# A change to a kernel

A Trainium2 kernel in Tile for eight cores. Each change is traced through the code before it is run; then its result is given, and at the end why.

## The inputs

From the reference program:

~~~python
D_MODEL = 1024
BATCH = 1
SEQ = 512
DEPTH = 2
N_EVEN = (DEPTH + 1) // 2
N_ODD = DEPTH // 2
EPS = 1e-6
S5_WIDTH = D_MODEL // 2
S5_GROUP = 16
S5_GROUPS = S5_WIDTH // S5_GROUP
S5_STATE = 64
DT_MIN = 1e-3
DT_MAX = 1e-1
SWA_HEADS = 8
SWA_HEAD_DIM = 64
SWA_WIDTH = SWA_HEADS * SWA_HEAD_DIM
DILATED_CONFIGS = ((128, 1), (512, 4), (2048, 16))
SWA_BLOCK = 128
ROPE_THETA = 10000.0
EVEN_IN = S5_WIDTH + 3 * SWA_WIDTH
EVEN_MIX = S5_WIDTH + SWA_WIDTH
MLSTM_HEADS = 8
MLSTM_HEAD_DIM = D_MODEL // MLSTM_HEADS
MLSTM_WIDTH = MLSTM_HEADS * MLSTM_HEAD_DIM
MLSTM_CHUNK = 64
CONV_WIDTH = 4
ODD_IN = 4 * MLSTM_WIDTH + 2 * MLSTM_HEADS
MLP_HIDDEN = 4 * D_MODEL
kernel_name = 'hybrid_s5_dilated_swa_mlstm_trunk'
~~~

The reference program's inputs, by name, type and shape, before any split over the cores:

~~~text
x: bfloat16 [1, 512, 1024]
norm_mix_g: bfloat16 [2, 1024]
norm_mlp_g: bfloat16 [2, 1024]
mlp_w1: bfloat16 [2, 1024, 4096]
mlp_w2: bfloat16 [2, 4096, 1024]
ev_w_in: bfloat16 [1, 1024, 2048]
s5_a_re: bfloat16 [1, 32, 64]
s5_a_im: bfloat16 [1, 32, 64]
s5_log_dt: bfloat16 [1, 32]
s5_b_re: bfloat16 [1, 32, 64, 16]
s5_b_im: bfloat16 [1, 32, 64, 16]
s5_c_re: bfloat16 [1, 32, 16, 64]
s5_c_im: bfloat16 [1, 32, 16, 64]
s5_d: bfloat16 [1, 512]
s5_w_glu: bfloat16 [1, 512, 512]
swa_q_g: bfloat16 [1, 64]
swa_k_g: bfloat16 [1, 64]
ev_w_out: bfloat16 [1, 1024, 1024]
od_w_in: bfloat16 [1, 1024, 4112]
od_b_gates: bfloat16 [1, 16]
od_conv_w: bfloat16 [1, 4, 2048]
od_conv_b: bfloat16 [1, 2048]
od_head_g: bfloat16 [1, 1024]
od_w_out: bfloat16 [1, 1024, 1024]
~~~

## The kernel

This version passes the check below. Parts that the changes do not touch are left out, as marked.

~~~python
import math
import numpy as np
import ml_dtypes
import concourse.bass as bass
from concourse import mybir
ALL = ("core_a", "core_b", "hbm")
AF = mybir.ActivationFunctionType
OP = mybir.AluOpType
F32 = mybir.dt.float32
BF = mybir.dt.bfloat16
AX = mybir.AxisListType
GROUPS = [list(range(8))]
EPS = 1e-6
# ... lines 14 to 20 stand in the diff
        "mlp_w2": (None, ALL, None),
        "s5_a_re": (None, ALL, None),
        "s5_a_im": (None, ALL, None),
# ... lines 24 to 32 left out
def _tables():
    ident = np.eye(128)
    p = np.arange(128)[:, None]
    j = np.arange(512)[None, :]
    mult = lambda d: ((d >= 0) & (d <= 128)) * 1.0 + ((d >= 0) & (d % 4 == 0)) * 1.0 + ((d >= 0) & (d % 16 == 0)) * 1.0
    mb = np.where(mult(p - (j - 384)) > 0, 0.0, -1e30)
    f = np.arange(128)[None, :]
    ctr = np.concatenate([mult(128 * (3 - m) + f - p) for m in range(4)], axis=1)
# ... lines 41 to 49 left out
    tb = np.concatenate([ident, rot, blk], axis=1).astype(ml_dtypes.bfloat16)
    tm = np.concatenate([mb, ctr], axis=1).astype(ml_dtypes.bfloat16)
    um = np.where(f < p, 1e30, 0.0)
    idx = np.concatenate([np.arange(9), 8.0 * np.arange(1, 65)])[None, :] * np.ones((128, 1))
    ti = np.concatenate([um, idx], axis=1).astype(np.float32)
    tf = np.concatenate([np.cos(ang), np.sin(ang)], axis=1).astype(np.float32)
    return tb, tm, ti, tf
def kernel(tc, ins, outs):
    nc = tc.nc
    out = outs[0]
    V, S, G, T, SY = nc.vector, nc.scalar, nc.gpsimd, nc.tensor, nc.sync
# ... lines 61 to 66 left out
    with tc.sbuf_pool(name="sb", bufs=1) as sb, tc.psum_pool(name="pp", bufs=1) as pp:
        cnt = [0]
        PERS = ("ye",)
        cur = [sb]
        def open_pool(name):
# ... lines 72 to 78 stand in the diff
                return sb.tile(shape, dt, name=f"{nm}{cnt[0]}", tag=nm, bufs=SHARED[nm])
            pool = sb if nm in PERS else cur[0]
            return pool.tile(shape, dt, name=f"{nm}{cnt[0]}")
        def ps(shape=(128, 512), dt=F32, tag="ps", bufs=8):
            cnt[0] += 1
            return pp.tile(list(shape), dt, name=f"ps{cnt[0]}", tag=tag, bufs=bufs)
        ev = open_pool("ev")
        xt = st([128, 4, 1024], BF, "xt")
        for t in range(4):
            SY.dma_start(out=xt[:, t, :], in_=ins["x"][0, t * 128:(t + 1) * 128, :])
        tb = sb.tile([128, tbl_b.shape[1]], BF, name="tb")
        S.dma_start(out=tb[:], in_=tb_d[:, :])
        prm = st([16, 128], BF, "prm")
# ... lines 92 to 95 left out
        S.dma_start(out=prma[0:2, :], in_=rows(flat("s5_a_re")))
        S.dma_start(out=prma[2:4, :], in_=rows(flat("s5_a_im")))
        idt = sb.tile([128, tbl_i.shape[1]], F32, name="idt")
        S.dma_start(out=idt[:], in_=ti_d[:, :])
        ldt = st([128, 2], BF, "ldt")
        for g in range(2):
            src = ins["s5_log_dt"][0, :].rearrange("(j g) -> g j", g=2)[g:g + 1, :]
            G.dma_start(out=ldt[g * 64:(g + 1) * 64, :], in_=src.broadcast_to([64, 2]))
        G.dma_start(out=prm[0:16, :], in_=rows(ins["norm_mix_g"][:, :].flatten()))
# ... lines 105 to 110 left out
        G.dma_start(out=prm2[27:28, 0:64], in_=ins["swa_q_g"][0:1, :])
        G.dma_start(out=prm2[27:28, 64:128], in_=ins["swa_k_g"][0:1, :])
        for h in range(2):
            G.dma_start(out=prm2[28:29, h * 64:(h + 1) * 64], in_=ins["s5_d"][0:1, :])
        win = st([128, 8, 256], BF, "win")
# ... lines 116 to 118 left out
        SY.dma_start(out=prm2[0:16, :], in_=rows(ins["norm_mlp_g"][:, :].flatten()))
        SY.dma_start(out=prm2[16:17, :], in_=ins["od_head_g"][0:1, :])
# ... lines 121 to 124 left out
        SY.dma_start(out=tf[:], in_=tf_d[:, :])
        tm = st([128, tbl_m.shape[1]], BF, "tm")
        SY.dma_start(out=tm[:], in_=tm_d[:, :])
        xo = st([64, 1024], BF, "xo")
        SY.dma_start(out=xo[:], in_=ins["x"][0, bass.ds(pid * 64, 64), :])
        ident, rot0, blk64 = tb[:, 0:128], tb[:, 128:256], tb[:, 256:384]
        maskb, ctr = tm[:, 0:512], tm[:, 512:1024].rearrange("p (m f) -> p m f", m=4)
        cosr, sinr = tf[:, 0:512], tf[:, 512:1024]
        um, idx = idt[:, 0:128], idt[:, 128:201]
        DEP = mybir.DependencyInfo(mybir.DependencyClass.Sync, mybir.DependencyReason.DATA)
        chain = []
        def load(o, i, after=None, depth=3):
# ... lines 137 to 148 left out
        def load_w1(l, after):
            w1 = st([128, 8, 512], BF, "w1_")
# ... lines 151 to 153 left out
        def load_w2(l, after):
            w2 = st([128, 4, 1024], BF, "w2_")
# ... lines 156 to 158 left out
        prT = sb.tile([128, 20], F32, name="prT")
# ... lines 160 to 172 left out
        def coll(o, i, **kw):
            with tc.collective(replica_groups=GROUPS, shared_outs=[o], sems=1) as cc:
                (recv,) = cc.sems
                inc = cc.remote_dma_broadcast_einops(o, i, remote_sem=recv, **kw)
                cc.wait_inc(recv, inc, acquire=[o])
# ... lines 178 to 181 left out
        def table(after, name="natural_log_exp_and_others"):
            t = nc.scalar.preload_act_table_set(name)
            if after is not None:
                tc.add_manual_dep(t.ins, after.ins.name, NOSYNC, reason="table order")
            return t
        def rms(xT, power):
            sq = st([128, 8, 64], BF, "sq")
            S.activation(out=sq[:], in_=xT[:], func=AF.Square)
            p = ps((128, 64))
            for k in range(8):
                T.matmul(p[:], ones[:], sq[:, k, :], start=(k == 0), stop=(k == 7))
            ln = st([128, 64], F32, "ln")
            S.activation(out=ln[:], in_=p[:], func=AF.Ln, scale=1.0 / 1024, bias=epsb[:])
            r = st([128, 64], F32, "r")
            S.activation(out=r[:], in_=ln[:], func=AF.Exp, scale=power)
            return r
        def warm(n):
            p = ps()
            for _ in range(n):
                T.matmul(p[:, 0:384], ident, tb[:], start=True, stop=True)
        def bcast(cc, sem, o, i, **kw):
            return cc.remote_dma_broadcast_einops(o, i, remote_sem=sem, **kw)
        def xa_set():
            return [st([128, 8, b - a, 64], BF, f"xa{b - a}") for a, b in PIECES]
        def block(outs_, sems):
            return tc.collective(replica_groups=GROUPS, shared_outs=outs_, sems=sems)
        PAT_X = dict(repeat="R p b f -> S p R b f")
        PAT_Y = dict(rearrange="R p S f -> S p R f")
        def rhs(xa, k):
            for i, (a, b) in enumerate(PIECES):
                if a <= k < b:
                    return xa[i][:, :, k - a, :]
        def v8(p):
            return p.rearrange("p (r f) -> p r f", r=8)
# ... lines 216 to 221 stand in the diff
        V.memset(dd[:], 0.0)
        xaT = st([128, 4, 8, 128], BF, "xaT")
        def cmul(E, orr, oi, a_r, a_i, b_r, b_i, shape, neg_im=False):
            t = [st(shape, F32, "cmg" if E is G else "cm") for _ in range(4)]
# ... lines 226 to 230 left out
            if neg_im:
                E.tensor_add(t[2][:], t[2][:], t[3][:])
                E.tensor_scalar(out=oi, in0=t[2][:], scalar1=-1.0, scalar2=0.0, op0=OP.mult, op1=OP.add)
            else:
                E.tensor_add(oi, t[2][:], t[3][:])
        def x_transpose(t):
            p = ps((128, 8, 128), BF)
            for k in range(8):
                T.transpose(p[:, k, :], xt[:, t, k * 128:(k + 1) * 128], ident)
            return p
        def x_evac(t, p):
            V.tensor_copy(out=xaT[:, t], in_=p[:])
        def gram(t):
            for k in range(8):
                T.matmul(gr[:, t, :], xaT[:, t, k, :], xaT[:, t, k, :], start=(k == 0), stop=(k == 7))
        manual = tc.manual_schedule(engines=MAN)
# ... lines 247 to 253 stand in the diff
        pprm = ps((128, 64), BF)
        T.transpose(pprm[:, 0:4], prma[:], ident[0:4, 0:4])
        x_evac(0, p0)
        V.tensor_copy(out=prT[:, 0:4], in_=pprm[:, 0:4])
        a32 = st([128, 3, 2], F32, "a32")
        V.tensor_copy(out=a32[:, 0:2, :], in_=prT[:, 0:4].rearrange("p (a j) -> p a j", a=2))
# ... lines 260 to 274 stand in the diff
        th = st([128, 2], F32, "th")
        V.scalar_tensor_tensor(out=th[:], in0=a32[:, 1, :], scalar=1.0 / (2 * math.pi), in1=dt[:], op0=OP.mult, op1=OP.mult)
        ex = st([128, 2, 9], F32, "ex")
        for j in range(2):
            S.activation(out=ex[:, j, :], in_=idx[:, 0:9], func=AF.Exp, scale=ar[:, j:j + 1])
        table(None, SIN_SET)
        ph = st([128, 2, 2, 73], F32, "ph")
        for j in range(2):
            V.tensor_scalar(out=ph[:, 0, j, :], in0=idx, scalar1=th[:, j:j + 1], scalar2=None, op0=OP.mult)
        V.tensor_scalar(out=ph[:, 1], in0=ph[:, 0], scalar1=0.25, scalar2=None, op0=OP.add)
        rd = st([128, 2, 2, 73], F32, "rd")
        MAGIC = 12582912.0
        V.tensor_scalar(out=rd[:], in0=ph[:], scalar1=MAGIC, scalar2=MAGIC, op0=OP.add, op1=OP.subtract)
        V.tensor_sub(ph[:], ph[:], rd[:])
# ... lines 289 to 299 stand in the diff
        for h in range(2):
            G.tensor_tensor(out=wuv[:, 4 * h:4 * h + 4], in0=win[:, 4 * h:4 * h + 4, 128:256], in1=gbf0[:, 4 * h:4 * h + 4].unsqueeze(2).broadcast_to([128, 4, 128]), op=OP.mult)
        gram(0)
        gram(1)
        pc = ps((128, 2, 64), BF)
        for i in range(2):
            T.transpose(pc[:, i, :], craw[:, i].rearrange("p a b -> p (a b)"), ident[0:64, 0:64])
# ... lines 307 to 312 stand in the diff
        V.tensor_mul(lp[:, 1], ex[:], sc[:, 0, :, 0:9])
        gram(2)
        gram(3)
        rho = st([128, 2, 2, 64], F32, "rho")
# ... lines 317 to 325 stand in the diff
        k3, k4 = st([128, 2], F32, "k3"), st([128, 2], F32, "k4")
        V.tensor_mul(k1[:], li, a32[:, 1, :])
        V.tensor_mul(k3[:], li, a32[:, 0, :])
        V.tensor_mul(k0[:], lr1[:], a32[:, 0, :])
        V.tensor_mul(k4[:], lr1[:], a32[:, 1, :])
        V.tensor_add(kr[:], k0[:], k1[:])
        V.tensor_sub(ki[:], k3[:], k4[:])
        V.tensor_mul(kr[:], kr[:], k2[:])
        V.tensor_mul(ki[:], ki[:], k2[:])
        bb = st([128, 2, 2, 16], F32, "bb")
        bc2 = lambda a: a.unsqueeze(2).broadcast_to([128, 2, 16])
# ... lines 337 to 344 stand in the diff
            h = slice(g * 64, (g + 1) * 64)
            for j in range(2):
# ... lines 347 to 354 stand in the diff
        for k in range(4):
            m0 = T.matmul(v4(pu[:]), wuv[:, k, :], xaT[:, :, k, :], start=(k == 0), stop=False)
        prb = ps()
        T.matmul(prb[:], on32[:], gm[:].rearrange("p t f -> p (t f)"), start=True, stop=True)
        rb0t = st([128, 512], F32, "rb0t")
# ... lines 360 to 365 stand in the diff
            for k in range(a, b):
                E.scalar_tensor_tensor(out=wlo[:, k], in0=win[:, k, 0:128], scalar=gmix[0][:, k:k + 1], in1=whi[:, k], op0=OP.mult, op1=OP.subtract)
        wst = st([64, 2, 2, 8, 128], BF, "wst")
        uv = st([128, 512], BF, "uv")
        wlo = st([128, 8, 128], BF, "wlo")
        pk = ps()
        pq = ps()
        for k in range(8):
            T.matmul(v4(pq[:]), whi[:, k, :], xaT[:, :, k, :], start=(k == 0), stop=False)
        pws = {}
        V.tensor_mul(uv[:], pu[:], rb0)
        for n, (i, j) in enumerate(((0, 0), (1, 0), (0, 1), (1, 1))):
            pws[i, j] = ps((64, 8, 128), BF)
            for l in range(8):
                T.transpose(pws[i, j][:, l, :], xbd[:, i, j, 7 - l, :], ident)
            if n % 2 == 0:
# ... lines 382 to 388 stand in the diff
        load_wout(wout_e, ins["ev_w_out"][0, :, :], 2, m0)
        w1_0 = load_w1(0, m0)
        w2_0 = load_w2(0, m0)
        pprm2 = ps((128, 64), BF)
        T.transpose(pprm2[:, 0:29], prm2[:], ident[0:29, 0:29])
        V.tensor_copy(out=pr2[:], in_=pprm2[:, 0:29])
        gmlp = [pr2[:, 0:8], pr2[:, 8:16]]
        for i in range(2):
            V.tensor_copy(out=rho[:, i], in_=ex[:, :, 8:9].broadcast_to([128, 2, 64]))
        V.memset(rho[:, :, :, 0:1], 0.0)
        V.tensor_scalar(out=dd[0:64, :], in0=ident[0:64, 0:64], scalar1=pr2[0:64, 28:29], scalar2=None, op0=OP.mult)
        g32 = st([128, 1], F32, "g32")
        V.tensor_copy(out=g32[64:128, :], in_=pr2[64:128, 27:28])
        V.tensor_scalar(out=g32[0:64, :], in0=pr2[0:64, 27:28], scalar1=0.125, scalar2=None, op0=OP.mult)
        cosg = cosr
# ... lines 404 to 409 stand in the diff
            for j in range(2):
                for l in range(8):
                    T.matmul(pvs[:, i, j, :], wst[:, i, j, l, :], u3[0:64, :, l], start=(l == 0), stop=(l == 7))
        for lag in range(8):
            o = pk[0:64, lag * 64:(lag + 1) * 64]
            n = 0
            for i in range(2):
                for j in range(2):
                    n += 1
                    T.matmul(o, xbd[:, i, j, lag, :], clb[:, i, j, 0, :], start=(n == 1), stop=(n == 4 and lag > 0))
            if lag == 0:
                T.matmul(o, dd[:], ident[:, 0:64], start=False, stop=True)
        kall = st([64, 8, 64], BF, "kall")
        S.activation(out=kall[:], in_=pk[0:64].rearrange("p (l c) -> p l c", l=8), func=AF.Copy)
        for k in range(8):
            T.matmul(v4(pq[:]), wlo[:, k, :], xaT[:, :, k, :], start=False, stop=(k == 7))
        pv = ps((128, 4, 128), BF)
        for t in range(4):
            T.transpose(pv[:, t, :], uv[:, t * 128:(t + 1) * 128], ident)
        S.activation(out=va[:, :, 64:128], in_=pv[:, :, 64:128], func=AF.Copy)
        rc = rotc.unsqueeze(1).broadcast_to([128, 2, 2, 64])
        rsn = rots.unsqueeze(1).broadcast_to([128, 2, 2, 64])
        ma, mb_, vm, zz = (st([128, 2, 2, 64], F32, "s5t") for _ in range(4))
# ... lines 433 to 437 left out
        V.tensor_tensor_scan(out=fl(zz[:]), data0=fl(rho[:]), data1=fl(vm[:]), initial=0.0, op0=OP.mult, op1=OP.add)
# ... lines 439 to 447 left out
        S.activation(out=qsq[:], in_=qk[:], func=AF.Square)
        pr = ps()
        T.matmul(pr[:], rotg[:], qk[:], start=True, stop=True)
        pm = ps()
        T.matmul(pm[:], blk64, qsq[:], start=True, stop=True)
        lnq = cur[0].tile([128, 512], F32, name="lnq", tag="f2", bufs=2)
        S.activation(out=lnq[:], in_=pm[:], func=AF.Ln, bias=epsb[:])
        rsq = lnq
        S.activation(out=rsq[:], in_=lnq[:], func=AF.Exp, scale=-0.5)
        t1 = st([128, 512], F32, "t1")
        V.tensor_mul(t1[:], qk[:], cosg)
        py = ps()
# ... lines 460 to 463 left out
        for l in range(8):
            for i in range(2):
                for j in range(2):
                    n += 1
                    T.matmul(py3[:, 1:64, l], clb[:, i, j, l + 1, :], ss[:, i, j, 0:63], start=False, stop=(n == 32), skip_group_check=True)
        t2 = cur[0].tile([128, 512], F32, name="t2", tag="f2", bufs=2)
# ... lines 470 to 475 left out
            V.tensor_mul(qT[:, c], t1[0:64, c], rsq[0:64, c])
            V.tensor_mul(kT[:, c], t1[64:128, c], rsq[64:128, c])
# ... lines 478 to 484 stand in the diff
            kn = (q + 1) * 128
            psc = ps()
            T.matmul(psc[:, 0:kn], qT[:, q * 128:kn], kT[:, 0:kn], start=True, stop=False)
            T.matmul(psc[:, 0:kn], ident, maskb[:, 384 - 128 * q:512], start=False, stop=True)
            V.tensor_reduce(out=negm[:, q:q + 1], in_=psc[:, 0:kn], axis=AX.X, op=OP.max, negate=True)
# ... lines 490 to 537 stand in the diff
        for k in range(8):
            T.transpose(pt0[:, k, :], xo[:, k * 128:(k + 1) * 128], ident[0:64, 0:64])
        warm(4)
        V.tensor_copy(out=x0T[:], in_=pt0[:])
        fold_gain(V, w1_0, gmlp[0])
        manual.__exit__(None, None, None)
        def out_proj(cc, sems, y, yr, w, xT, xa, keep=None):
            n = bcast(cc, sems[0], yr[:], y[:].rearrange("p (s f) -> p s f", s=8), **PAT_Y)
            cc.wait_inc(sems[0], n, acquire=[yr[:]])
            xn = st([128, 8, 64], F32, "xn")
            inc = []
            for i, (a, b) in enumerate(PIECES):
                p = ps((128, b - a, 64))
                for d in range(a, b):
                    for r in range(8):
                        T.matmul(p[:, d - a, :], w[:, r, d * 128:(d + 1) * 128], yr[:, r, :], start=(r == 0), stop=(r == 7))
                xs = st([128, b - a, 64], BF, f"xs{b - a}")
# ... lines 555 to 571 stand in the diff
                        if k + m == 0 and hook:
                            hook(mm)
# ... lines 574 to 587 stand in the diff
                pb = [ps() for _ in range(a, b)]
                if i == 0:
# ... lines 590 to 617 stand in the diff
        od = open_pool("od")
        owin = st([128, 8, 4, 128], BF, "owin")
        wg = st([128, 8, 2], BF, "wg")
        bg = st([128, 1], BF, "bg")
        def load_odd(mm):
            osrc = ins["od_w_in"][0, :, :].rearrange("(k p) c -> p k c", p=128)
            with nc.allow_non_contiguous_dma(reason="gate columns"):
                for i in range(2):
                    load(wg[:, :, i:i + 1], osrc[:, :, bass.ds(pid + 4096 + 8 * i, 1)], mm)
                    load(bg[i * 64:(i + 1) * 64, 0:1], ins["od_b_gates"][0:1, bass.ds(pid + 8 * i, 1)].broadcast_to([64, 1]))
# ... lines 628 to 634 left out
        r1_box = []
        def stat1():
            r1_box.append(rms(x1T, -1.0))
        def odd_constants():
            wgf = st([128, 8, 2], F32, "wgf")
            G.tensor_tensor(out=wgf[:], in0=wg[:], in1=gmix[1].unsqueeze(2).broadcast_to([128, 8, 2]), op=OP.mult)
            G.tensor_copy(out=wgr[:], in_=wgf[:].unsqueeze(3).broadcast_to([128, 8, 2, 64]))
            G.tensor_copy(out=bg32[:], in_=bg[:, 0:1])
            for i in range(2):
                for j in range(4):
                    G.tensor_scalar(out=cdg[:, i, j, :], in0=ident, scalar1=pr2[:, 17 + 5 * i + j:18 + 5 * i + j], scalar2=None, op0=OP.mult)
# ... lines 646 to 652 stand in the diff
        wg2 = wgr[:].rearrange("p k i c -> p k (i c)")
        ws = [wg2, owin[:, :, 0], owin[:, :, 1], owin[:, :, 2], owin[:, :, 3]]
        pj = []
        def inproj(m, a, b):
            for k in range(a, b):
                mm = T.matmul(v8(pj[m][:]), ws[m][:, k, :], rhs(xa2, k), start=(k == 0), stop=(k == 7))
            return mm
        red = {}
        sq2 = st([128, 8, 64], BF, "sq")
        def reduce_mm(rcv, i):
            a, b = PIECES[i]
            red[i] = ps((128, b - a, 64))
            for r in range(8):
                T.matmul(red[i][:], ident, rcv[i][:, r], start=(r == 0), stop=(r == 7))
        def scale_add(i, r1, xT, o):
            a, b = PIECES[i]
            t = st([128, b - a, 64], F32, "tt")
            V.tensor_mul(t[:], red[i][:], r1[:].unsqueeze(1).broadcast_to([128, b - a, 64]))
            V.tensor_add(o[:], t[:], xT[:, a:b, :])
            return t
        def keep_x2(i, t):
# ... lines 674 to 701 stand in the diff
            ln = st([128, 64], F32, "ln")
# ... lines 703 to 728 stand in the diff
        w2_1 = load_w2(1, mo)
        gt = st([128, 512], F32, "gt")
        V.tensor_mul(gt[:], pj[0][:], rb2)
        fa = st([64, 512], F32, "fa")
        S.activation(out=fa[:], in_=gt[64:128, :], func=AF.Abs, bias=bg32[64:128, :])
        S.activation(out=fa[:], in_=fa[:], func=AF.Exp, scale=-1.0)
        S.activation(out=fa[:], in_=fa[:], func=AF.Ln, bias=1.0)
        fm = st([64, 512], F32, "fm")
        V.tensor_scalar(out=fm[:], in0=gt[64:128, :], scalar1=bg32[64:128, :], scalar2=0.0, op0=OP.add, op1=OP.min)
        qps = []
        def qk_scale(i):
            qp = st([128, 515], BF, "qp")
            V.memset(qp[:, 0:3], 0.0)
            V.tensor_mul(qp[:, 3:515], pj[1 + i][:], rb2)
            qps.append(qp)
        def qk_conv(i):
            p = ps()
# ... lines 746 to 748 left out
            S.activation(out=o[:], in_=p[:], func=AF.Silu, bias=cb[i])
# ... lines 750 to 752 left out
        table(None, SIN_SET)
        inproj(3, 0, 3)
        qT_ = qk_conv(0)
# ... lines 756 to 761 stand in the diff
        ig = st([64, 512], F32, "ig")
        V.scalar_tensor_tensor(out=ig[:], in0=gt[0:64, :], scalar=bg32[0:64, :], in1=Fc[:], op0=OP.add, op1=OP.subtract)
        Mx = st([128, 512], F32, "Mx")
        V.tensor_tensor_scan(out=Mx[0:64], data0=ig[:], data1=ig[:], initial=0.0, op0=OP.max, op1=OP.max)
        pac = ps((128, 4))
# ... lines 767 to 787 stand in the diff
            S.activation(out=Dt[s][:, 128:512 - 128 * s], in_=Mx[:, 128 * (s + 1):512], func=AF.Exp, scale=-1.0, bias=acol[:, s:s + 1])
        for s in range(4):
            S.activation(out=Dt[s][:, 0:128], in_=Md[:, s, :], func=AF.Exp, scale=-1.0, bias=acol[:, s:s + 1])
        pss = []
        for s in range(4):
# ... lines 793 to 800 stand in the diff
            w = 512 - 128 * s
# ... lines 802 to 808 stand in the diff
        S.activation(out=em[:], in_=fmx[:], func=AF.Exp, scale=-2.0, bias=lneps[:])
        S.activation(out=og[:], in_=og[:], func=AF.Exp, scale=-1.0)
        ddn = st([128, 512], F32, "ddn")
        nsq = st([128, 512], BF, "nsq")
        tot = st([128, 512], F32, "tot")
        pms = ps()
        for s in range(4):
            w = 512 - 128 * s
            T.matmul(pn[:, s * 128:512], v2[:, s, :], pts[s][:, 0:w], start=(s == 0), stop=(s == 3), skip_group_check=True)
            T.matmul(pd[:, s * 128:512], ones[:], pts[s][:, 0:w], start=(s == 0), stop=(s == 3), skip_group_check=True)
        y2 = st([128, 512], BF, "ye")
        HV = (slice(0, 256), slice(256, 512))
# ... lines 821 to 829 stand in the diff
        for c in HV:
            V.scalar_tensor_tensor(out=og[:, c], in0=pn[:, c], scalar=pr2[:, 16:17], in1=og[:, c], op0=OP.mult, op1=OP.mult)
        for c in HV:
            V.tensor_mul(y2[:, c], og[:, c], tot[:, c])
        warm(6)
        fold_gain(V, w1_1, gmlp[1])
        od.__exit__(None, None, None)
# ... lines 837 to 858 stand in the diff
            scale_add(i, r3_box[0], x3T, xs)
            p = ps((64, b - a, 128), BF)
            for d in range(b - a):
                T.transpose(p[:, d, :], xs[:, d, :], ident)
            xf = st([64, b - a, 128], BF, f"xf{b - a}")
# ... lines 864 to 881 stand in the diff
~~~

## The check

Each version is built for the chip and then run in the instruction-level simulator with its race detector on. The run must end, and the outputs must be finite and agree with the reference within bounds. A version can fail by a data race, a semaphore race, a deadlock, NaN or inf, wrong values, a read of memory that it has not written, or a refusal by the build. The simulator fills memory that was never written with NaN and refuses most reads of bytes that still belong to an earlier tile. Tile gives a tile its slot at its first write; tiles of one tag take their slots in the order in which the code first writes them, while other ready work may be reordered; a deadlock over slots is found when the kernel is built.

## Change 1, to the kernel above

~~~diff
--- before.py
+++ after.py
@@ -14,7 +14,8 @@
 TWO_PI = 6.283185
 SIN_SET = "silu_and_others"
 GELU_SET = "gelu_apprx_tanh_and_others"
-PIECES = ((0, 3), (3, 6), (6, 8))
+PIECES = ((0, 2), (2, 4), (4, 6), (6, 8))
+NP = len(PIECES)
 def input_shard_spec():
     return {
         "mlp_w1": (None, None, ALL),
@@ -72,7 +73,7 @@
             guard = tc.sbuf_pool(name=name, bufs=1, reuse_waits="tile")
             cur[0] = guard.__enter__()
             return guard
-        SHARED = {"xa3": 4, "xa2": 2, "snd3": 2, "snd2": 1, "rcv3": 2, "rcv2": 1, "xs3": 4, "xs2": 2, "xf3": 2, "xf2": 1, "yr": 1, "wout": 2, "rl": 2, "h": 4, "tt": 2, "sq": 1, "ln": 1, "r": 4, "xn": 2, "cm": 4, "cmg": 4, "w1_": 1, "w2_": 1}
+        SHARED = {"xa2": 8, "snd2": 3, "rcv2": 4, "xs2": 4, "xf2": 4, "yr": 1, "wout": 2, "rl": 2, "h": 4, "tt": 4, "sq": 1, "ln": 1, "r": 4, "xn": 2, "cm": 4, "cmg": 4, "w1_": 1, "w2_": 1}
         def st(shape, dt=F32, nm="t"):
             cnt[0] += 1
             if nm in SHARED:
@@ -216,6 +217,7 @@
         xbd = st([128, 2, 2, 8, 64], BF, "xbd")
         clb = st([128, 2, 2, 9, 64], BF, "clb")
         V.memset(xbd[:], 0.0)
+        V.memset(clb[:], 0.0)
         va = st([128, 4, 128], BF, "va")
         V.memset(va[:, :, 0:64], 1.0)
         dd = st([128, 64], BF, "dd")
@@ -247,7 +249,7 @@
         manual.__enter__()
         table(None)
         pw0 = ps()
-        for _ in range(34):
+        for _ in range(14):
             T.matmul(pw0[:, 0:128], ones[:], ones[:], start=True, stop=True)
         gr = ps((128, 4, 128))
         p0 = x_transpose(0)
@@ -260,15 +262,15 @@
         V.tensor_copy(out=a32[:, 2, :], in_=ldt[:])
         dt = st([128, 2], F32, "dt")
         S.activation(out=dt[:], in_=a32[:, 2, :], func=AF.Exp)
-        p1 = x_transpose(1)
-        p2 = x_transpose(2)
         gmix = [prT[:, 4:12], prT[:, 12:20]]
         gbf0 = gbf[:, 0, :]
+        p1 = x_transpose(1)
+        pprm1 = ps((128, 64), BF)
+        T.transpose(pprm1[:, 0:16], prm[:], ident[0:16, 0:16])
+        V.tensor_copy(out=prT[:, 4:20], in_=pprm1[:, 0:16])
+        V.tensor_copy(out=gbf0, in_=gmix[0])
+        p2 = x_transpose(2)
         k0, k1, k2, kr, ki = (st([128, 2], F32, "kk") for _ in range(5))
-        V.tensor_mul(k0[:], a32[:, 0, :], a32[:, 0, :])
-        V.tensor_mul(k1[:], a32[:, 1, :], a32[:, 1, :])
-        V.tensor_add(k0[:], k0[:], k1[:])
-        V.reciprocal(out=k2[:], in_=k0[:])
         x_evac(1, p1)
         ar = st([128, 2], F32, "ar")
         V.tensor_mul(ar[:], a32[:, 0, :], dt[:])
@@ -289,11 +291,11 @@
         sc = st([128, 2, 2, 73], F32, "sc")
         S.activation(out=sc[:], in_=ph[:], func=AF.Sin, scale=TWO_PI)
         p3 = x_transpose(3)
-        pprm1 = ps((128, 64), BF)
-        T.transpose(pprm1[:, 0:16], prm[:], ident[0:16, 0:16])
-        V.tensor_copy(out=prT[:, 4:20], in_=pprm1[:, 0:16])
-        V.tensor_copy(out=gbf0, in_=gmix[0])
         x_evac(2, p2)
+        V.tensor_mul(k0[:], a32[:, 0, :], a32[:, 0, :])
+        V.tensor_mul(k1[:], a32[:, 1, :], a32[:, 1, :])
+        V.tensor_add(k0[:], k0[:], k1[:])
+        V.reciprocal(out=k2[:], in_=k0[:])
         S.activation(out=xaT[:, 3], in_=p3[:], func=AF.Copy)
         G.tensor_copy(out=craw[:, :, 1, :], in_=craw[:, :, 0, :])
         wuv = win[:, :, 128:256]
@@ -307,6 +309,7 @@
         cc32 = st([128, 2, 2, 16], F32, "cc32")
         for g in range(2):
             S.activation(out=cc32[g * 64:(g + 1) * 64], in_=pc[g * 64:(g + 1) * 64].rearrange("p i (j g c) -> p i j g c", j=2, g=2)[:, :, :, g, :], func=AF.Copy)
+        whi = st([128, 8, 128], BF, "whi")
         table(None)
         lp = st([128, 2, 2, 9], F32, "lp")
         V.tensor_mul(lp[:, 0], ex[:], sc[:, 1, :, 0:9])
@@ -317,9 +320,10 @@
         rotc, rots = sc[:, 1, :, 9:73], sc[:, 0, :, 9:73]
         lpb = lambda i, a, b: lp[:, i, :, a:b].unsqueeze(3).broadcast_to([128, 2, b - a, 16])
         bbb = lambda i, n: i.unsqueeze(2).broadcast_to([128, 2, n, 16])
-        V.memset(clb[:], 0.0)
         clc = st([128, 2, 2, 9, 16], BF, "clc")
         cmul(G, clc[:, 0], clc[:, 1], lpb(0, 0, 9), lpb(1, 0, 9), bbb(cc32[:, 0], 9), bbb(cc32[:, 1], 9), [128, 2, 9, 16], neg_im=True)
+        gm = cur[0].tile([128, 4, 128], F32, name="gm", tag="f2", bufs=2)
+        V.tensor_tensor(out=gm[:], in0=gr[:], in1=ident.unsqueeze(1).broadcast_to([128, 4, 128]), op=OP.mult)
         lr1 = st([128, 2], F32, "lr1")
         V.tensor_scalar(out=lr1[:], in0=lp[:, 0, :, 1], scalar1=-1.0, scalar2=None, op0=OP.add)
         li = lp[:, 1, :, 1]
@@ -337,8 +341,6 @@
         b32 = st([128, 2, 2, 16], F32, "b32")
         V.tensor_copy(out=b32[:], in_=braw[:])
         cmul(V, bb[:, 0], bb[:, 1], bc2(kr[:]), bc2(ki[:]), b32[:, 0], b32[:, 1], [128, 2, 16])
-        gm = cur[0].tile([128, 4, 128], F32, name="gm", tag="f2", bufs=2)
-        V.tensor_tensor(out=gm[:], in0=gr[:], in1=ident.unsqueeze(1).broadcast_to([128, 4, 128]), op=OP.mult)
         xc = st([128, 2, 2, 8, 16], BF, "xc")
         cmul(V, xc[:, 0], xc[:, 1], lpb(0, 0, 8), lpb(1, 0, 8), bbb(bb[:, 0], 8), bbb(bb[:, 1], 8), [128, 2, 8, 16])
         for g in range(2):
@@ -347,8 +349,7 @@
                 c0 = (2 * j + g) * 16
                 V.tensor_copy(out=xbd[h, :, j, :, c0:c0 + 16], in_=xc[h, :, j])
                 G.tensor_copy(out=clb[h, :, j, :, c0:c0 + 16], in_=clc[h, :, j])
-        whi = st([128, 8, 128], BF, "whi")
-        for k in range(8):
+        for k in range(5):
             S.activation(out=whi[:, k], in_=win[:, k, 0:128], func=AF.Copy, scale=gmix[0][:, k:k + 1])
         v4 = lambda p: p.rearrange("p (t f) -> p t f", t=4)
         pu = ps()
@@ -360,6 +361,8 @@
         S.activation(out=rb0t[:], in_=prb[:], func=AF.Ln, scale=1.0 / 1024, bias=epsb[:])
         S.activation(out=rb0t[:], in_=rb0t[:], func=AF.Exp, scale=-0.5)
         rb0 = rb0t[:]
+        for k in range(5, 8):
+            S.activation(out=whi[:, k], in_=win[:, k, 0:128], func=AF.Copy, scale=gmix[0][:, k:k + 1])
         for k in range(4, 8):
             T.matmul(v4(pu[:]), wuv[:, k, :], xaT[:, :, k, :], start=False, stop=(k == 7))
         def make_wlo(E, a, b):
@@ -382,7 +385,6 @@
                 V.tensor_copy(out=wst[:, i, j], in_=pws[i, j][:])
             else:
                 S.activation(out=wst[:, i, j], in_=pws[i, j][:], func=AF.Copy)
-        make_wlo(V, 0, 8)
         wglu = sb.tile([64, 8, 64], BF, name="wglu")
         load(wglu[:], ins["s5_w_glu"][0, :, :].rearrange("(r p) c -> p r c", p=64), m0)
         wout_e = st([128, 8, 1024], BF, "wout")
@@ -404,6 +406,10 @@
         V.tensor_scalar(out=cosg, in0=cosr, scalar1=g32[:], scalar2=None, op0=OP.mult)
         rotg = st([128, 128], F32, "rotg")
         V.tensor_scalar(out=rotg[:], in0=rot0, scalar1=g32[:], scalar2=None, op0=OP.mult)
+        make_wlo(V, 0, 4)
+        wl32 = cur[0].tile([128, 4, 128], F32, name="wl32", tag="f2", bufs=2)
+        G.tensor_tensor(out=wl32[:], in0=win[:, 4:8, 0:128], in1=gmix[0][:, 4:8].unsqueeze(2).broadcast_to([128, 4, 128]), op=OP.mult)
+        G.tensor_tensor(out=wlo[:, 4:8], in0=wl32[:], in1=whi[:, 4:8], op=OP.subtract)
         u3 = uv[:].rearrange("p (c l) -> p c l", l=8)
         pvs = ps((128, 2, 2, 64))
         for i in range(2):
@@ -478,7 +484,7 @@
         ya = st([64, 512], BF, "ya")
         table(None, GELU_SET)
         S.activation(out=ya[:], in_=py[0:64, :], func=AF.Gelu_apprx_tanh)
-        table(None, "exp_and_others")
+        table(None)
         negm = st([128, 4], F32, "negm")
         pes, pscs = [], []
         def scores(q):
@@ -490,48 +496,57 @@
             pe = st([128, 4, 128], BF, "pe")
             S.activation(out=pe[:, 0:q + 1, :].rearrange("p a b -> p (a b)"), in_=psc[:, 0:kn], func=AF.Exp, bias=negm[:, q:q + 1])
             pes.append(pe)
-        def weigh(q, glu_rs=()):
-            kn = (q + 1) * 128
+        pTs = {}
+        def turn(q):
             ppt = ps((128, 4, 128), BF)
             for k in range(q + 1):
                 T.transpose(ppt[:, k, :], pes[q][:, k, :], ident)
-            pT = cur[0].tile([128, 4, 128], BF, name=f"pT{q}", tag="pT", bufs=3)
-            V.tensor_mul(pT[:, 0:q + 1, :], ppt[:, 0:q + 1, :], ctr[:, 3 - q:4, :])
-            for r in glu_rs:
+            pTs[q] = cur[0].tile([128, 4, 128], BF, name=f"pT{q}", tag="pT", bufs=3)
+            V.tensor_mul(pTs[q][:, 0:q + 1, :], ppt[:, 0:q + 1, :], ctr[:, 3 - q:4, :])
+        def weigh(q):
+            for k in range(q + 1):
+                T.matmul(po[:, q * 128:(q + 1) * 128], va[:, k, :], pTs[q][:, k, :], start=(k == 0), stop=(k == q))
+        def glu(a, b):
+            for r in range(a, b):
                 T.matmul(pz[0:64, :], wglu[:, r, :], yall[:, r, :], start=(r == 0), stop=(r == 7))
-            for k in range(q + 1):
-                T.matmul(po[:, q * 128:kn], va[:, k, :], pT[:, k, :], start=(k == 0), stop=(k == q))
         ye = st([128, 512], BF, "ye")
         rcd = cur[0].tile([128, 512], F32, name="rcd", tag="f2", bufs=2)
         def normalize(a, b):
-            V.reciprocal(out=rcd[64:128, a:b], in_=po[0:64, a:b])
+            S.activation(out=rcd[0:64, a:b], in_=po[0:64, a:b], func=AF.Ln)
+            S.activation(out=rcd[64:128, a:b], in_=rcd[0:64, a:b], func=AF.Exp, scale=-1.0)
             V.tensor_mul(ye[64:128, a:b], po[64:128, a:b], rcd[64:128, a:b])
         scores(0)
         scores(1)
         yall = st([64, 8, 512], BF, "wout")
         yr = st([128, 8, 64], BF, "yr")
         xa1 = xa_set()
-        blk_a = block([yall[:], yr[:]] + [x[:] for x in xa1], 5)
+        blk_a = block([yall[:], yr[:]] + [x[:] for x in xa1], 2 + NP)
         cc = blk_a.__enter__()
         n = bcast(cc, cc.sems[0], yall[:], ya[:], repeat="R p f -> S p R f")
         cc.wait_inc(cc.sems[0], n, acquire=[yall[:]])
         po = ps()
         scores(2)
         scores(3)
+        turn(0)
+        turn(1)
+        pz = ps()
+        glu(0, 1)
         weigh(0)
-        pz = ps()
-        weigh(1, (0,))
-        weigh(2, (1, 2, 3))
+        weigh(1)
+        turn(2)
+        glu(1, 4)
         normalize(0, 256)
-        for r in (4, 5, 6, 7):
-            T.matmul(pz[0:64, :], wglu[:, r, :], yall[:, r, :], start=False, stop=(r == 7))
-        tz = st([64, 512], BF, "tz")
-        S.activation(out=tz[:], in_=pz[0:64, :], func=AF.Tanh, scale=0.5)
-        table(None)
+        turn(3)
+        glu(4, 8)
+        weigh(2)
         weigh(3)
-        V.tensor_scalar(out=tz[:], in0=tz[:], scalar1=0.5, scalar2=0.5, op0=OP.mult, op1=OP.add)
+        tz = st([64, 512], F32, "tz")
+        V.tensor_scalar(out=tz[:], in0=pz[0:64, :], scalar1=-43.0, scalar2=None, op0=OP.max)
+        S.activation(out=tz[:], in_=tz[:], func=AF.Exp, scale=-1.0)
+        S.activation(out=tz[:], in_=tz[:], func=AF.Ln, bias=1.0)
+        normalize(256, 384)
+        S.activation(out=tz[:], in_=tz[:], func=AF.Exp, scale=-1.0)
         V.tensor_mul(ye[0:64, :], tz[:], ya[:])
-        normalize(256, 384)
         normalize(384, 512)
         x0T = sb.tile([128, 8, 64], F32, name="x0T")
         pt0 = ps((128, 8, 64), BF)
@@ -555,17 +570,17 @@
                 V.tensor_add(xs[:], p[:], xT[:, a:b, :])
                 if keep is not None:
                     keep.append(xs)
-                if i == 2:
-                    cc.wait_inc(sems[1], inc[0], acquire=[xa[0][:]])
+                if i >= 2:
+                    cc.wait_inc(sems[i - 1], inc[i - 2], acquire=[xa[i - 2][:]])
                 inc.append(bcast(cc, sems[1 + i], xa[i][:], xs[:], **PAT_X))
                 V.tensor_add(xn[:, a:b, :], p[:], xT[:, a:b, :])
-            for i in (1, 2):
+            for i in (NP - 2, NP - 1):
                 cc.wait_inc(sems[1 + i], inc[i], acquire=[xa[i][:]])
             return xn
-        def mlp(xa, w1, w2, rcvs, cc, hook, before_last, before_w2, mid, tail):
+        def mlp(xa, w1, w2, rcvs, cc, hook, before_last, mid, between, tail):
             sems = cc.sems
             pz = [ps() for _ in range(4)]
-            for a, b in PIECES[:2]:
+            for a, b in PIECES[:-1]:
                 for k in range(a, b):
                     for m in range(4):
                         mm = T.matmul(v8(pz[m][:]), w1[:, k, m * 128:(m + 1) * 128], rhs(xa, k), start=(k == 0), stop=False)
@@ -574,14 +589,13 @@
             before_last()
             hs = []
             for m in range(4):
-                for k in range(*PIECES[2]):
+                for k in range(*PIECES[-1]):
                     T.matmul(v8(pz[m][:]), w1[:, k, m * 128:(m + 1) * 128], rhs(xa, k), start=False, stop=(k == 7))
                 rl = st([128, 512], F32, "rl")
                 S.activation(out=rl[:], in_=pz[m][:], func=AF.Relu)
                 h = st([128, 512], BF, "h")
                 V.tensor_mul(h[:], pz[m][:], rl[:])
                 hs.append(h)
-            before_w2()
             def w2_piece(i):
                 a, b = PIECES[i]
                 snd = st([128, 8, b - a, 64], BF, f"snd{b - a}")
@@ -590,28 +604,31 @@
                     for m in range(4):
                         for d in range(a, b):
                             T.matmul(pb[d - a][:], w2[:, m, d * 128:(d + 1) * 128], hs[m][:], start=(m == 0), stop=(m == 3))
-                else:
-                    for d in range(a, b):
+                for d in range(a, b):
+                    if i > 0:
                         for m in range(4):
                             T.matmul(pb[d - a][:], w2[:, m, d * 128:(d + 1) * 128], hs[m][:], start=(m == 0), stop=(m == 3))
-                for d in range(a, b):
-                    if d % 2 == 0:
+                    if d == 7:
+                        S.activation(out=snd[:, 0:4, 1, :], in_=v8(pb[1][:])[:, 0:4], func=AF.Copy)
+                        V.tensor_copy(out=snd[:, 4:8, 1, :], in_=v8(pb[1][:])[:, 4:8])
+                    elif d % 2 == 0:
                         S.activation(out=snd[:, :, d - a, :], in_=v8(pb[d - a][:]), func=AF.Copy)
+                        between(d)
                     else:
                         V.tensor_copy(out=snd[:, :, d - a, :], in_=v8(pb[d - a][:]))
                 return bcast(cc, sems[i], rcvs[i][:], snd[:], rearrange="R p S b f -> S p R b f")
-            n0 = w2_piece(0)
+            n = [w2_piece(0)]
             mid()
-            n1 = w2_piece(1)
-            cc.wait_inc(sems[0], n0, acquire=[rcvs[0][:]])
-            n2 = w2_piece(2)
-            cc.wait_inc(sems[1], n1, acquire=[rcvs[1][:]])
-            tail(n2)
+            n.append(w2_piece(1))
+            for i in range(2, NP):
+                cc.wait_inc(sems[i - 2], n[i - 2], acquire=[rcvs[i - 2][:]])
+                n.append(w2_piece(i))
+            tail(n)
         def rcv_set():
             return [st([128, 8, b - a, 64], BF, f"rcv{b - a}") for a, b in PIECES]
         manual = tc.manual_schedule(engines=MAN)
         manual.__enter__()
-        x1T = out_proj(cc, cc.sems[1:5], ye, yr, wout_e, x0T, xa1)
+        x1T = out_proj(cc, cc.sems[1:2 + NP], ye, yr, wout_e, x0T, xa1)
         blk_a.__exit__(None, None, None)
         ev.__exit__(None, None, None)
         cur[0] = sb
@@ -646,7 +663,7 @@
         xa2 = xa_set()
         rbc = st([128, 8, 64], F32, "rbc")
         rcv0 = rcv_set()
-        blk_b = block([o[:] for o in rcv0] + [x[:] for x in xa2] + [rbc[:]], 7)
+        blk_b = block([o[:] for o in rcv0] + [x[:] for x in xa2] + [rbc[:]], 2 * NP + 1)
         cc = blk_b.__enter__()
         x2T = st([128, 8, 64], F32, "xn")
         incx = []
@@ -674,28 +691,38 @@
             a, b = PIECES[i]
             V.tensor_add(x2T[:, a:b, :], t[:], x1T[:, a:b, :])
             S.activation(out=sq2[:, a:b, :], in_=x2T[:, a:b, :], func=AF.Square)
-        def send_x2(i, xs):
-            return bcast(cc, cc.sems[3 + i], xa2[i][:], xs[:], **PAT_X)
-        def tail_x2(n2):
-            xs, ts, nx = [], [], []
-            for i in range(2):
-                reduce_mm(rcv0, i)
-            for i in range(2):
-                a, b = PIECES[i]
-                xs.append(st([128, b - a, 64], BF, f"xs{b - a}"))
-                ts.append(scale_add(i, r1_box[0], x1T, xs[i]))
-                nx.append(send_x2(i, xs[i]))
-            for i in range(2):
+        nx = []
+        def send_x2(i):
+            a, b = PIECES[i]
+            xs = st([128, b - a, 64], BF, "xs2")
+            t = scale_add(i, r1_box[0], x1T, xs)
+            nx.append(bcast(cc, cc.sems[NP + i], xa2[i][:], xs[:], **PAT_X))
+            return t
+        def got_x2(i):
+            cc.wait_inc(cc.sems[NP + i], nx[i], acquire=[xa2[i][:]])
+        def between_0(d):
+            if d == 4:
+                reduce_mm(rcv0, 0)
+            if d == 6:
+                reduce_mm(rcv0, 1)
+        def rcv_last(rcvs, i, n):
+            cc.wait_inc(cc.sems[i], n[i], acquire=[rcvs[i][:]])
+        def tail_x2(n):
+            pj.extend(ps() for _ in range(3))
+            ts = [send_x2(0), send_x2(1)]
+            rcv_last(rcv0, 2, n)
+            reduce_mm(rcv0, 2)
+            ts.append(send_x2(2))
+            for i in range(3):
                 keep_x2(i, ts[i])
-            cc.wait_inc(cc.sems[2], n2, acquire=[rcv0[2][:]])
-            reduce_mm(rcv0, 2)
-            xs.append(st([128, 2, 64], BF, "xs2"))
-            t2_ = scale_add(2, r1_box[0], x1T, xs[2])
-            nx.append(send_x2(2, xs[2]))
-            keep_x2(2, t2_)
-            pj.extend(ps() for _ in range(5))
-            cc.wait_inc(cc.sems[3], nx[0], acquire=[xa2[0][:]])
-            inproj(0, 0, 3)
+            got_x2(0)
+            inproj(0, 0, 2)
+            inproj(1, 0, 2)
+            rcv_last(rcv0, 3, n)
+            reduce_mm(rcv0, 3)
+            keep_x2(3, send_x2(3))
+            got_x2(1)
+            inproj(0, 2, 4)
             pr2s = ps((128, 64))
             for k in range(8):
                 T.matmul(pr2s[:], ones[:], sq2[:, k, :], start=(k == 0), stop=(k == 7))
@@ -703,26 +730,30 @@
             S.activation(out=ln[:], in_=pr2s[:], func=AF.Ln, scale=1.0 / 1024, bias=epsb[:])
             r2 = st([128, 64], F32, "r")
             S.activation(out=r2[:], in_=ln[:], func=AF.Exp, scale=-0.5)
-            nr = bcast(cc, cc.sems[6], rbc[:], r2[:], repeat="R p f -> S p R f")
-            inproj(1, 0, 3)
-            cc.wait_inc(cc.sems[4], nx[1], acquire=[xa2[1][:]])
-            inproj(0, 3, 6)
-            inproj(1, 3, 6)
-            cc.wait_inc(cc.sems[5], nx[2], acquire=[xa2[2][:]])
-            inproj(0, 6, 8)
-            inproj(1, 6, 8)
-            cc.wait_inc(cc.sems[6], nr, acquire=[rbc[:]])
-            tail_box.append(inproj(2, 0, 8))
+            nr = bcast(cc, cc.sems[2 * NP], rbc[:], r2[:], repeat="R p f -> S p R f")
+            inproj(1, 2, 4)
+            inproj(2, 0, 4)
+            got_x2(2)
+            for m in range(3):
+                inproj(m, 4, 6)
+            got_x2(3)
+            for m in range(3):
+                tail_box.append(inproj(m, 6, 8))
+            cc.wait_inc(cc.sems[2 * NP], nr, acquire=[rbc[:]])
+            pj.extend(ps() for _ in range(2))
         def fold_owin(a, b):
             for k in range(a, b):
                 V.tensor_scalar(out=owin[:, k], in0=owin[:, k], scalar1=gmix[1][:, k:k + 1], scalar2=None, op0=OP.mult)
+        def before_last_0():
+            stat1()
+            odd_constants()
         def mid_0():
             fold_owin(0, 8)
         tail_box = []
-        mlp(xa1, w1_0, w2_0, rcv0, cc, load_odd, stat1, odd_constants, mid_0, tail_x2)
+        mlp(xa1, w1_0, w2_0, rcv0, cc, load_odd, before_last_0, mid_0, between_0, tail_x2)
         blk_b.__exit__(None, None, None)
         rb2 = rbc[:].rearrange("p r f -> p (r f)")
-        mo = tail_box[0]
+        mo = tail_box[2]
         wout_o = st([128, 8, 1024], BF, "wout")
         load_wout(wout_o, ins["od_w_out"][0, :, :], 1, mo)
         w1_1 = load_w1(1, mo)
@@ -756,6 +787,7 @@
         kT_ = qk_conv(1)
         table(None)
         inproj(3, 3, 8)
+        inproj(4, 0, 8)
         qkT = [qT_, kT_]
         Fc = st([64, 512], F32, "Fc")
         V.tensor_tensor_scan(out=Fc[:], data0=fm[:], data1=fa[:], initial=0.0, op0=OP.add, op1=OP.subtract)
@@ -767,21 +799,21 @@
         for s in range(4):
             T.matmul(pac[:, s:s + 1], ig[0:1, s * 128:(s + 1) * 128], on32[0:1, 0:1], start=True, stop=True)
         S.activation(out=Mx[64:128], in_=Mx[0:64], func=AF.Copy)
-        inproj(4, 0, 8)
-        acol = st([128, 4], F32, "acol")
-        V.tensor_scalar(out=acol[:], in0=pac[:], scalar1=-0.5 * math.log(128.0), scalar2=None, op0=OP.add)
-        Md = st([128, 4, 128], F32, "Md")
-        V.tensor_tensor(out=Md[:], in0=Mx[:].rearrange("p (a b) -> p a b", a=4), in1=um.unsqueeze(1).broadcast_to([128, 4, 128]), op=OP.add)
         vt = st([128, 512], BF, "vt")
         V.tensor_mul(vt[:], pj[3][:], rb2)
         pv2 = ps((128, 4, 128), BF)
         for t in range(4):
             T.transpose(pv2[:, t, :], vt[:, t * 128:(t + 1) * 128], ident)
+        og = st([128, 512], F32, "og")
+        V.tensor_mul(og[:], pj[4][:], rb2)
+        acol = st([128, 4], F32, "acol")
+        V.tensor_scalar(out=acol[:], in0=pac[:], scalar1=-0.5 * math.log(128.0), scalar2=None, op0=OP.add)
+        Md = st([128, 4, 128], F32, "Md")
+        V.tensor_tensor(out=Md[:], in0=Mx[:].rearrange("p (a b) -> p a b", a=4), in1=um.unsqueeze(1).broadcast_to([128, 4, 128]), op=OP.add)
         v2 = st([128, 4, 128], BF, "v2")
         V.tensor_copy(out=v2[:], in_=pv2[:])
         fmx = st([128, 512], F32, "fmx")
         G.tensor_tensor(out=fmx[0:64], in0=Fc[:], in1=Mx[0:64], op=OP.add)
-        G.tensor_scalar(out=fmx[0:64], in0=fmx[0:64], scalar1=-27.0, scalar2=None, op0=OP.max)
         G.tensor_copy(out=fmx[64:128], in_=fmx[0:64])
         Dt = [st([128, 512], BF, "Dt") for _ in range(4)]
         for s in range(3):
@@ -793,8 +825,6 @@
             w = 512 - 128 * s
             pss.append(ps())
             T.matmul(pss[s][:, 0:w], qkT[1][:, s * 128:(s + 1) * 128], qkT[0][:, s * 128:512], start=True, stop=True)
-        og = st([128, 512], F32, "og")
-        V.tensor_mul(og[:], pj[4][:], rb2)
         pn, pd = ps(), ps()
         pts = []
         for s in range(4):
@@ -802,7 +832,7 @@
             t = st([128, 512], BF, "P")
             V.tensor_mul(t[:, 0:w], pss[s][:, 0:w], Dt[s][:, 0:w])
             pts.append(t)
-        V.tensor_scalar(out=og[:], in0=og[:], scalar1=-43.0, scalar2=None, op0=OP.max)
+        G.tensor_scalar(out=og[:], in0=og[:], scalar1=-43.0, scalar2=None, op0=OP.max)
         S.activation(out=og[:], in_=og[:], func=AF.Exp, scale=-1.0)
         S.activation(out=og[:], in_=og[:], func=AF.Ln, bias=1.0)
         em = st([128, 512], F32, "em")
@@ -821,9 +851,10 @@
         for c in HV:
             S.activation(out=nsq[:, c], in_=pn[:, c], func=AF.Square)
             T.matmul(pms[:, c], onesm[:], nsq[:, c], start=True, stop=True)
-            S.activation(out=ddn[:, c], in_=pd[:, c], func=AF.Square, scale=1e-3)
+            V.tensor_scalar(out=tot[:, c], in0=pd[:, c], scalar1=1e-3, scalar2=None, op0=OP.mult)
+            V.tensor_mul(ddn[:, c], tot[:, c], tot[:, c])
+            V.scalar_tensor_tensor(out=ddn[:, c], in0=em[:, c], scalar=2.8e17, in1=ddn[:, c], op0=OP.min, op1=OP.max)
         for c in HV:
-            V.tensor_max(ddn[:, c], ddn[:, c], em[:, c])
             V.tensor_add(tot[:, c], pms[:, c], ddn[:, c])
             S.activation(out=tot[:, c], in_=tot[:, c], func=AF.Ln)
             S.activation(out=tot[:, c], in_=tot[:, c], func=AF.Exp, scale=-0.5)
@@ -837,22 +868,22 @@
         cur[0] = sb
         yr2 = st([128, 8, 64], BF, "yr")
         xa3 = xa_set()
-        with block([yr2[:]] + [x[:] for x in xa3], 4) as cc:
+        with block([yr2[:]] + [x[:] for x in xa3], 1 + NP) as cc:
             xs3 = []
             x3T = out_proj(cc, cc.sems, y2, yr2, wout_o, x2T, xa3, xs3)
         fin = open_pool("fin")
         xgp = [st([64, 8, (b - a) * 128], BF, "xg")[:] for a, b in PIECES]
         rcv1 = rcv_set()
-        blk_d = block([o[:] for o in rcv1] + xgp, 6)
+        blk_d = block([o[:] for o in rcv1] + xgp, 2 * NP)
         cc = blk_d.__enter__()
         r3_box = []
         def stat3():
             r3_box.append(rms(x3T, -1.0))
         sends = []
         def go(i):
-            return bcast(cc, cc.sems[3 + i], xgp[i], sends[i][:].rearrange("p a b -> p (a b)"), repeat="R p f -> S p R f")
+            return bcast(cc, cc.sems[NP + i], xgp[i], sends[i][:].rearrange("p a b -> p (a b)"), repeat="R p f -> S p R f")
         def done(i, n):
-            cc.wait_inc(cc.sems[3 + i], n, acquire=[xgp[i]])
+            cc.wait_inc(cc.sems[NP + i], n, acquire=[xgp[i]])
         def rows_out(i):
             a, b = PIECES[i]
             xs = st([128, b - a, 64], BF, f"xs{b - a}")
@@ -864,18 +895,22 @@
             S.activation(out=xf[:], in_=p[:], func=AF.Copy)
             sends.append(xf)
             return go(i)
-        def tail_out(n2):
+        def tail_out(n):
             reduce_mm(rcv1, 0)
             reduce_mm(rcv1, 1)
             no = [rows_out(0), rows_out(1)]
-            cc.wait_inc(cc.sems[2], n2, acquire=[rcv1[2][:]])
+            rcv_last(rcv1, 2, n)
             reduce_mm(rcv1, 2)
             no.append(rows_out(2))
-            for i in range(3):
+            rcv_last(rcv1, 3, n)
+            reduce_mm(rcv1, 3)
+            done(0, no[0])
+            no.append(rows_out(3))
+            for i in range(1, NP):
                 done(i, no[i])
-        mlp(xa3, w1_1, w2_1, rcv1, cc, None, stat3, lambda: None, lambda: None, tail_out)
+        mlp(xa3, w1_1, w2_1, rcv1, cc, None, stat3, lambda: None, lambda d: None, tail_out)
         blk_d.__exit__(None, None, None)
         manual.__exit__(None, None, None)
         for i, (a, b) in enumerate(PIECES):
-            (SY, S, SY)[i].dma_start(out=out[0, :, a * 128:b * 128].rearrange("(r f) d -> f r d", f=64), in_=xgp[i])
+            (SY, S)[i % 2].dma_start(out=out[0, :, a * 128:b * 128].rearrange("(r f) d -> f r d", f=64), in_=xgp[i])
         fin.__exit__(None, None, None)
~~~

### Trace

1. Hunks in order.
 - `PIECES` becomes four pairs, `NP = 4`.
 - `SHARED`: 2-wide tags only; `snd2` 3, `xa2` 8, `rcv2`/`xs2`/`xf2`/`tt` 4.
 - `clb` memset moves up; warm matmuls 34 to 14.
 - `pprm1`, `prT[:, 4:20]`, `gbf0` move up; `k0..k2` move down.
 - `whi` allocated earlier, filled 0-4 then 5-7; `gm` earlier.
 - `wlo` split between V (0-3) and G (4-7, through `wl32`, tag `f2`).
 - Attention: `turn`/`weigh`/`glu`; `normalize` by Ln/Exp; sigmoid by Exp/Ln/Exp; table set changed.
 - `out_proj`, `mlp`: waits and sends for NP pieces; hooks changed.
 - `blk_b` and `tail_x2`: 9 semaphores, new projection order.
 - mLSTM: `inproj(4)`, `vt`, `og` earlier; clamp on `fmx` gone; `ddn` rebuilt on V.
 - Last blocks: 5 and 8 semaphores; four output DMAs.

2. Space. One 2-wide piece `[128, 8, 2, 64]` BF is 2048 bytes per partition. `xa`: before 4·3072+2·2048 = 16384, now 8·2048 = 16384. `rcv`: 8192 both. `snd`: 8192 to 6144. `xs`: 2048 to 1024. `xf`: 2048 both. `tt`: 1536 to 2048. `tz` in F32 adds 1024 and `wl32` shares `f2`. The net change is negative, so space closes.

3. Early reorder. Does anything read `prT[:, 4:20]` or `gbf0` before its write? The writer `V.tensor_copy(out=prT[:, 4:20], in_=pprm1[:, 0:16])` now precedes every printed use, among them G's `wuv` product, `whi`, `make_wlo`. `k2` is written by `V.reciprocal` after `x_evac(2, p2)`, and first read at `V.tensor_mul(kr[:], kr[:], k2[:])`. `k0` and `k1` are overwritten only after that reciprocal, in V's program order. `clb` is zeroed before G's copies. `gm` reads `gr` after `gram(3)`, whose input `xaT[:, 3]` comes from ScalarE; no PE instruction before `gram(3)` waits on `gm`. Closed.

4. `wlo`. `make_wlo(V, 0, 4)` covers k = 0..3; G computes `wl32 = win*gmix` and `wlo[:, 4:8] = wl32 - whi`, the same formula as the `scalar_tensor_tensor`. The operands are all SBUF, which the Trainium skill requires of GpSimd. `win[:, :, 0:128]` is not touched by `wuv`, which is columns 128:256. `whi[:, 4]` comes from the first loop and 5..7 from the second, both earlier. The sole reader, the `pq` loop with `wlo`, comes after. Closed.

5. Tag `f2`, two slots. First writes: `gm` slot 0, `wl32` slot 1, `lnq` slot 0 once the `prb` matmul has read `gm`, `t2` slot 1 once G has subtracted, `rcd` after the `qT`/`kT` products read `rsq`. No release depends on a later tile of the tag that waits for the slot it frees, among the printed lines. Closed.

6. Attention. Does `pT` with `bufs=3` deadlock? `turn(0..2)` take three slots; `turn(3)` needs the slot that `weigh(0)` frees, and `weigh(0)` stands earlier on PE and needs only `pT0`. V meets `normalize(0, 256)` before `pT3`; that product needs ScalarE's Ln/Exp of `po`, which need `weigh(0)`, `weigh(1)`, both earlier. No cycle.
 `glu(0,1)`, `(1,4)`, `(4,8)` give r = 0..7 once, start at 0 and stop at 7; `pz` and `po` are separate tiles, so other matmuls do not clear its bits. In `po`, each `weigh` finishes its group before the next `start`; `start` clears bits, not data, per the Trainium skill's PSUM page. Reads of that bank against later matmuls are ordered by same-bank dependency tracking.

7. New numerics. `rcd[0:64] = Ln(po[0:64])`, then `rcd[64:128] = Exp(-…)`; the input is a sum of weighted exponentials whose row maximum contributes a positive weight, so it is above 0. The later product reads `rcd[64:128]`, just written. The gate becomes exp(-ln(1+exp(-z))), equal to the former 0.5·tanh(z/2)+0.5; the clamp at -43 bounds exp at about 4.7e18. `table(None)` selects the set holding both exp and ln. Closed.

8. `out_proj` semaphores. Slice `[1:6]` has five: index 0 for `yr`, 1..4 for pieces. i = 2 waits `sems[1], inc[0]`; i = 3 waits `sems[2], inc[1]`; the end loop waits i = 2, 3. Each is met once. Block C has 5, the same.

9. `mlp`. Pieces 0 and 1 go out; i = 2 waits index 0, i = 3 waits index 1, `tail` waits 2 and 3. In `blk_b`: 0..3 receive, 4..7 `xa2`, 8 `rbc`, nine in all. In `blk_d`: 0..3 and 4..7; `done(0)`, then 1..3. No semaphore carries two streams. `cc` in the closures is the variable rebound to the current block.
 `between(d)` runs at d = 0, 2, 4, 6. `reduce_mm(rcv0, 0)` at d = 4 follows the wait on index 0; `reduce_mm(rcv0, 1)` at d = 6 follows index 1. The d = 7 branch fills `snd[:, 0:4, 1]` on ScalarE and `4:8` on V: all eight rows; both read one bank, which Tile serializes.

10. `snd2` has three slots for four sends: piece 3 overwrites slot 0, still inside the block. Could broadcast 0 still be reading it? The wait on index 0 shows incoming data, not that the own send has been read everywhere. The new first write has to wait for the release of the old tile, and that release depends on all its accessors, the broadcast among them. No printed line exempts the remote send. Nor does broadcast 0 depend on piece 3, so no cycle is visible. Closed by the release rule, though this is the most novel reuse.

11. Other slots. `xs2`: four per phase, reused only after the block holding their sends has exited. `xa3` takes `xa1`'s slots, after `mlp` 0. `tt`: four tiles, each read by `keep_x2`.
 PSUM: in `tail_x2` the live tiles are at most three `pj`, current `red` tiles, `pr2s` and draining `pb`; each `red` is read by V without needing a later bank. Eight slots suffice.

12. `tail_x2` cover. `inproj(0)`: 0-2, 2-4, 4-6, 6-8; `inproj(1)` the same; `inproj(2)`: 0-4, 4-6, 6-8; each after the matching `got_x2`. `sq2` is complete after `keep_x2(3, …)` and before `pr2s`. `tail_box[2]` exists. `pj[3]`, `pj[4]` are appended before `inproj(3, 0, 3)` and `inproj(4, 0, 8)`. Across cores, each wait needs only sends that stand earlier in the same program.

13. mLSTM. Does removing the -27 clamp make inf? `Mx >= ig` and `ig = i - Fc`, so `fmx = Fc + Mx >= i`, the input gate. `exp(-2·fmx)` overflows only for gates near -44 or below, not expected of these gates. The min with 2.8e17 replaces the cap (e^54 times 1e-6 is 2.8e17, if `lneps` is ln EPS; its line is left out). `tot` serves as a temporary before `tot = pms + ddn`; V's two reads are ordered. `og`'s clamp on G is SBUF only and precedes the Exp. Closed.

14. Forecast. Each added wait has one increment, every moved read keeps its writer ahead, and slots and banks free without a cycle. The riskiest new access is the fourth `snd` in slot 0 while the first broadcast may be reading; it is held by the tile release on all accessors. The version should pass.

Verdict before the run: it passes the check (chance of passing: 76 in 100).

### Result

The version passed the check.

## Why change 1 passed

A near version deadlocked:

~~~text
concourse.bass_interp.DeadlockException: Deadlock detected!
Tile tt188_1092 (needed by I-1093, InstTensorTensor from kernel.py::687) is waiting for a slot of tag 'tt' of pool 'sb' (bufs=2); all of that tag's slots are held by tt183_1072, tt185_1077.
If the tiles on a line above must be live at the same time, raise bufs= for their tag or give some of them another tag.
Core 0, ins I-1094, InstTensorTensor from kernel.py::688 deadlocked waiting for instruction I-1093, InstTensorTensor from kernel.py::687 to complete in instruction I-1094
[cut]
~~~

From that version to this one:

~~~diff
--- before.py
+++ after.py
@@ -74,5 +74,5 @@
             cur[0] = guard.__enter__()
             return guard
-        SHARED = {"xa2": 8, "snd2": 3, "rcv2": 4, "xs2": 4, "xf2": 4, "yr": 1, "wout": 2, "rl": 2, "h": 4, "tt": 2, "sq": 1, "ln": 1, "r": 4, "xn": 2, "cm": 4, "cmg": 4, "w1_": 1, "w2_": 1}
+        SHARED = {"xa2": 8, "snd2": 3, "rcv2": 4, "xs2": 4, "xf2": 4, "yr": 1, "wout": 2, "rl": 2, "h": 4, "tt": 4, "sq": 1, "ln": 1, "r": 4, "xn": 2, "cm": 4, "cmg": 4, "w1_": 1, "w2_": 1}
         def st(shape, dt=F32, nm="t"):
             cnt[0] += 1
~~~

The place most likely to break is `tt` in `tail_x2`. `scale_add` writes `t` and `send_x2` returns it, so each `t` lives until `keep_x2` adds it into `x2T`. The changed code runs `ts = [send_x2(0), send_x2(1)]`, then `ts.append(send_x2(2))`, and only then `keep_x2(i, ts[i])` for the first three. Three tiles are therefore live together; the fourth comes after those three reads. `"tt": 4` covers that.

With `"tt": 2`, the near version's only difference, `tt183_1072` and `tt185_1077` hold both slots while `tt188_1092` waits. In code order `xs` and `tt` alternate and `reduce_mm(rcv0, 2)` takes one name in between, which fits 183, 185, 188 as pieces 0, 1 and 2. The slots free only at `keep_x2(0, …)` and `keep_x2(1, …)`, which stand behind the blocked `V.tensor_mul(t[:], red[i][:], …)`. That V keeps code order there fits the deadlock but is not shown, since `MAN` and the rest of the message are not printed.

The rule is in the message: tiles of a tag live at the same time need that many `bufs`. Before change 1 two slots sufficed, because `keep_x2` for pieces 0 and 1 preceded the third `scale_add`.

On a chip. No chip run of this version is shown, and a pass in the simulator leaves that open.

The trace in hindsight. The forecast was right, but no step closed the real risk. Step 11 came nearest and did not set the third `send_x2` against `keep_x2`. Its "`tt`: four tiles, each read by `keep_x2`" is false: eight are made, and the four from `rows_out` are read only inside `scale_add`.

Step 14 named `snd` slot 0 as riskiest. Step 10 rests on an assumed release of a broadcast's source; this pass supports it for the simulator only. Step 13 leans on the left-out `lneps` and on gates "not expected"; its -44 omits the printed `bias=lneps[:]`, which would move it to about -51 if `lneps` is ln 1e-6. The pass settles that doubt for the test's inputs only. The byte sums in step 2 recount correctly.

To carry over. When a reordering moves a tile's last read behind later allocations of its tag, count the tiles written before that read on the same engine and compare the count with the tag's `bufs`.
